# A change to a kernel

A Trainium2 kernel in raw Bass. Each change is traced through the code before it is run; then its result is given, and at the end why.

## The inputs

From the reference program:

~~~python
D_MODEL = 1024
BATCH = 1
SEQ = 512
DEPTH = 1
HEAD_DIM = 64
A_HEADS = 6
A_BRANCHES = ((128, 1), (512, 4), (2048, 16))
B_HEADS = 4
B_KEY_DIM = 32
B_VAL_DIM = 64
B_GATE_RANK = 16
B_GATE_TAU = 16.0
B_CHUNK = 16
C_HEADS = 6
C_BLOCK = 256
C_TOPK = 3
C_QCHUNK = 16
REL_BUCKETS = 32
REL_MAX_DIST = 2048
D_FF = 4 * D_MODEL
EPS = 1e-6
NEG_INF = -1e30
A_WIDTH = A_HEADS * HEAD_DIM
B_QK = B_HEADS * B_KEY_DIM
B_WIDTH = B_HEADS * B_VAL_DIM
C_WIDTH = C_HEADS * HEAD_DIM
MIX_WIDTH = A_WIDTH + B_WIDTH + C_WIDTH
IN_SIZES = (A_WIDTH, A_WIDTH, A_WIDTH, B_QK, B_QK, B_WIDTH, B_WIDTH, B_GATE_RANK, C_WIDTH, C_WIDTH, C_WIDTH)
IN_WIDTH = sum(IN_SIZES)
DEPTH_2 = 2
GRID_W = 64
CTX_LEN = 256
MLA_HEADS = 8
QK_NOPE = 64
QK_ROPE = 32
V_HEAD = 64
Q_LORA = 384
KV_LORA = 256
AXIS_ROPE = QK_ROPE // 2
ROPE_BASE = 10000.0
Q_BLOCK = 128
FNET_GROUPS = 4
FNET_GROUP_W = 64
FNET_W = FNET_GROUPS * FNET_GROUP_W
HYENA_W = 256
HYENA_CONV = 3
FILTER_EMB = 33
FILTER_ORDER = 64
OFF_Q = 0
def setup_inputs(seed=0):
    out = dict(first_inputs(seed))
    for name, value in second_inputs(seed + 1).items():
        if name != "x":
            out[name + "_2"] = value
    return out
def setup_inputs(seed=0):
    import zlib
    import numpy as np
    out = dict(_drawn_inputs(seed))
    spreads = {}
    factors = {'norm1_w': 3.53,
     'gla_b_a': 3.81,
     'gla_norm_w': 8.0,
     'norm2_w': 3.112,
     'final_norm_w': 2.7,
     'ctx_2': 4.752,
     'norm1_g_2': 3.416,
     'q_norm_g_2': 8.0,
     'kv_norm_g_2': 8.0,
     'hy_conv_b_2': 8.0,
     'hy_b1_2': 7.602,
     'hy_freq_2': 8.0,
     'hy_b2_2': 5.654,
     'norm2_g_2': 4.334}
    for name, (base, spread) in spreads.items():
        noise = np.random.default_rng([zlib.crc32(name.encode()), seed]).standard_normal(out[name].shape)
        drawn = base * np.exp(spread * noise) if base else spread * noise
        out[name] = __import__('jax').numpy.asarray(drawn.astype(out[name].dtype))
    for name, factor in factors.items():
        out[name] = (out[name] * factor).astype(out[name].dtype)
    return out
~~~

## The kernel

This version passes the check below. Parts that the changes do not touch are left out, as marked.

~~~python
import math
from contextlib import ExitStack
import numpy as np
import concourse.bass as bass
from concourse import mybir
F32 = mybir.dt.float32
F32R = mybir.dt.float32r
ALU = mybir.AluOpType
ACT = mybir.ActivationFunctionType
AX = mybir.AxisListType
P = 128
D = 1024
KT = D // P
S = 512
SC = 256
T2 = S + SC
DH = 64
EPS = 1e-6
A_HEADS = 6
B_HEADS, B_DK, B_DV, B_RANK, B_CHUNK, B_TAU = 4, 32, 64, 16, 16, 16.0
C_HEADS = 6
NCHUNK = S // B_CHUNK
# ... lines 23 to 26 left out
NOPE, ROPE = 64, 32
# ... lines 28 to 36 left out
STRIP = 640
def rel_bucket(n):
    n = np.maximum(n, 0)
    exact = REL_BUCKETS // 2
    logv = (np.log(np.maximum(n, 1).astype(np.float32) / exact) / np.float32(math.log(REL_MAX / exact)))
    large = np.minimum(exact + (logv * (REL_BUCKETS - exact)).astype(np.int32), REL_BUCKETS - 1)
    return np.where(n < exact, n, large)
def shape_constants():
    f64 = np.float64
    c = {}
    c["ident"] = np.eye(P)
    c["row"] = np.tile(np.arange(11) == 5, (P, 1)).astype(f64)
# ... lines 49 to 55 stand in the diff
    c["bucket_of"][:REL_BUCKETS] = np.arange(REL_BUCKETS)[:, None] == rel_bucket(dist)[None, :]
    times = (dist <= 128) * 1.0 + (dist % 4 == 0) + (dist % 16 == 0)
    log_a = np.where((dist >= 0) & (times > 0), np.log(np.maximum(times, 1)), NEG)
    c["log_reach"] = np.zeros((P, STRIP))
    c["log_reach"][:A_HEADS] = log_a
    c["log_reach"][A_HEADS:A_HEADS + C_HEADS] = np.where(dist >= 0, 0.0, NEG)
    inv = (np.float32(10000.0) ** (-np.arange(0, 16, 2, dtype=np.float32) / 16)).astype(np.float32)
    tok = np.arange(S)
    ang = np.concatenate([(tok // 64).astype(np.float32)[:, None] * inv, (tok % 64).astype(np.float32)[:, None] * inv], 1)
    j = np.arange(ROPE)
    which = j // 16 * 8 + j % 8
    c["rope"] = np.tile(np.cos(ang)[:, which].T, (P // ROPE, 1))
    c["rope_sin"] = np.tile(np.sin(ang)[:, which].T, (P // ROPE, 1))
    first_half = np.where(np.arange(P) % 16 < 8, 1.0, -1.0)
    c["sign"] = np.stack([-first_half, first_half], 1)
    g = np.arange(P)
    same = g[:, None] // 64 == g[None, :] // 64
# ... lines 73 to 80 stand in the diff
    return np.ascontiguousarray(table.reshape(k // P, P, m).transpose(1, 0, 2).reshape(P, -1))
def sequence_tables():
    out = {}
    for L, name in ((S, "x"), (SC, "c")):
        t = np.arange(L)
# ... lines 86 to 102 left out
        ang = (np.float32(2.0 * math.pi) * t.astype(np.float32)[:, None] / np.float32(L) * fr).astype(np.float32)
# ... lines 104 to 114 left out
    flat, at = [], {}
    for k, rows in out.items():
        at[k] = (len(flat), len(rows), rows[0].shape[1])
# ... lines 118 to 123 left out
    plan, at = {}, 0
# ... lines 125 to 138 left out
        self.sems, self.counts, self.at = {}, {}, {}
# ... lines 140 to 143 left out
    def did(self, name, key):
        name, part = PART_OF.get(name, (name, None))
        key = key if part is None else (part, key)
        assert (name, key) not in self.at, (name, key)
        self.counts[name] = self.counts.get(name, 0) + 1
        self.at[name, key] = self.counts[name]
        return self.sem(name), 1
    def when(self, name, key):
        name, part = PART_OF.get(name, (name, None))
        key = key if part is None else (part, key)
        return self.sem(name), (self.known[name, key] if self.known else 1)
# ... lines 155 to 157 left out
    def did(self):
        self.total += 16
        return self.sem, 16
def build(nc, dr, out_t, plan, known):
    with ExitStack() as top:
        led = Ledger(nc, top, known)
        did, when = led.did, led.when
# ... lines 165 to 177 left out
        C = {n: keep("c_" + n, [P, CONST_W[n]]) for n in CONSTS if n not in ("bucket_of", "log_reach", "rope_sin")}
# ... lines 179 to 188 left out
        def place(name, shape, offset, dtype=F32):
            assert arena + offset + 4 * int(np.prod(shape[1:])) <= nc.sbuf_usable_end, name
            return nc.alloc_sbuf_tensor_at(name, shape, dtype, offset=arena + offset)
        HS_1 = place("normed_1", [P, 2, KT, S], 0, F32R)
        V = place("values", [P, S // P, D], 32768)
# ... lines 194 to 196 left out
        bucket_of = place("c_bucket_of", [P, STRIP], 70656)
        log_reach = place("c_log_reach", [P, STRIP], 73216)
# ... lines 199 to 201 left out
                 [again(f"att_prob_odd_{i}", [(i + 1) * P], kept, at)
                  for i, (kept, at) in enumerate((("s_fw1", 0), ("c_dft64", 0), ("s_fw3", 4 * S), ("c_rope", 0)))]]
        ST = [place("strips_0", [P, S], 86016), place("strips_1", [P, S], 88064), again("strips_2", [S], "s_fw3"), B_[:, 4, :]]
        cond_in = place("cond_in", [P, 3, 2 * KT], 86016)
        att_st = place("att_stat", [P, 8, 4], 110784)
# ... lines 207 to 214 stand in the diff
        gla["state"] = beside("state", [NCHUNK, DH], 0)
        mix_6, mix_7 = tile("mix_6", 7), tile("mix_7", 8)
        HS_T1 = place("mix_split_1", [P, 2, KT, S], 0, F32R)
        G1 = place("hidden_1", [P, 2, 2 * GROUP, S], 32768, F32R)
        act_tmp_1 = place("hidden_tmp_1", [P, 2, S], 65536)
# ... lines 220 to 238 left out
        VH = place("v_heads", [P, 2, MH * 2 * DH], 73760, F32R)
# ... lines 240 to 259 left out
        psum = top.enter_context(nc.psum_tensor("psum", [P, 8, 512], F32))
# ... lines 261 to 268 left out
        def bank(b, w=512, n=1):
            if n == 1:
                return psum[:, b, 0:w]
            return psum[:, b:b + 2, :].rearrange("p b w -> p (b w)")[:, 0:w]
# ... lines 273 to 279 left out
        bank_of = {}
# ... lines 281 to 314 left out
        MOD_LATE = [(t, half) for half in range(2) for t in range(48)]
# ... lines 316 to 326 left out
        def in1_kept(i, b):
            dst, src = in1_home(i), psum[:, b, :]
            if i not in [q for q, _ in PAIRS]:
                return dst, src
            dst, src = (x.rearrange("p (b c) -> p b c", c=P) for x in (dst, src))
            return dst[:, :, ::-1], src
# ... lines 333 to 338 left out
            return IN1[BEFORE + u] if BEFORE + u < len(IN1) else None
        GATE, VT, PAIR, KTOK, U_AT, CARRY, GATES, ROOTS = 4, 14, 18, 50, 53, 81, (105, 113), 102
        SPLIT_MIX = {113: 0, 114: 1, 115: 2, 116: 5, 117: 6, 118: 3, 119: 4}
        OUT_ORDER, OUT_CUTS = [0, 1, 2, 5, 6, 3, 4, 7], (2, 4, 6, 7)
        def gap_step(h):
            s = (h - PAIR + 3) // 2
            return s if (h - PAIR) % 2 and 0 <= s < B_CHUNK else None
        def u_step(h):
            g, r = divmod(h - U_AT, 6)
            return 4 * g + r if 0 <= g < 4 and r < 4 else None
        def u_taken(h):
            g, r = divmod(h - U_AT, 6)
            return g if 0 <= g < 4 and r == 4 else None
        def carry_step(h):
            return divmod(h - CARRY, 8) if 0 <= h - CARRY < 16 else None
        def carry_after(h, n):
            pr, r = divmod(h - CARRY - 7 - n, 8)
            return pr if r == 0 and 0 <= pr < 2 else None
        def prob_columns(u, i):
            x = att_pt[u % 2]
            if i == 0:
                return x[:, 0:P].unsqueeze(1)[:, :, ::-1]
# ... lines 361 to 453 left out
        def tensor_program(pe):
# ... lines 455 to 528 left out
            def product_as_made(tag, tiles, x, ranges, x_ready, evac, bs, at, order=range(KT), places=None, ends=True):
                for k in range(KT + 1):
                    if k < KT:
                        pe.wait_ge(*when(*x_ready(k)[0]))
                    for parts, kk in ((((0, 0), (1, 0)), k), (((0, 1),), k - 1)):
# ... lines 534 to 537 left out
                        for (i, _), b, load in zip(tiles, bs, at):
# ... lines 539 to 543 left out
                            for part_w, part_x in parts:
                                for r, (lo, hi) in enumerate(ranges):
                                    to, c = (r, 0) if places is None else places[r]
# ... lines 547 to 645 left out
            def project_values(half, banks):
                for t in range(4):
                    bank_of["v1", half, t] = banks[t]
                for s in range(4):
                    j = split_at[use_load("w_v1", (half, s), split=True)]
                    pe.wait_ge(*when(lo_of(j), j))
                    for jj in range(2):
# ... lines 653 to 659 left out
                        if jj:
                            m.then_inc(*did("gemm", ("v1", half, s)))
# ... lines 662 to 665 left out
            def linear_at(h):
                def home(step):
                    b = bank_of["gla", step] = take(1, "gla")
                    wait_bank(b)
                    return b
                if h == GATE:
                    b = home("gate")
                    pe.wait_ge(*when(*in1_keep(16)))
                    m = pe.matmul(bank(b), small["w_a2"][0:B_RANK, :], B_[0:B_RANK, 4, :], start=True, stop=True)
                    m.then_inc(*did("gla_pe", "gate"))
                    freed[b] = [("gla_vec", "z")]
                if h in (VT, VT + 2):
                    f = (h - VT) // 2
                    b = home(("vt", f))
                    for t in range(4):
                        pe.wait_ge(*when("in1_vec" if t % 2 else "in1_act", ("v", 0, t)))
                        m = pe.transpose(psum[:, b, t * P:(t + 1) * P], V[:, t, f * P:(f + 1) * P], C["ident"][:, :])
                    m.then_inc(*did("gla_pe", ("vt", f)))
                    freed[b] = [("gla_vec" if f else "gla_act", ("vt", f))]
                if PAIR <= h < PAIR + 2 * B_CHUNK:
                    s, pr = divmod(h - PAIR, 2)
                    n = NCHUNK * (B_CHUNK - s)
                    b = home(("pairs", s, pr))
                    pe.wait_ge(*when("gla_pool", ("qk_decay", s)))
                    m = pe.matmul(bank(b, n), C["spread"][64 * pr:64 * pr + 64, :], gla["decays"][64 * pr:64 * pr + 64, s % 2, 0:n],
                                  start=True, stop=True)
                    m.then_inc(*did("gla_pe", ("pairs", s, pr)))
                    freed[b] = [("gla_vec", ("times_v", s, pr))]
                if h == KTOK:
                    b = home("ktok")
                    pe.wait_ge(*when("gla_pool", "k_end"))
                    for t in range(4):
                        m = pe.transpose(psum[:, b, t * P:(t + 1) * P], gla["kt"][:, t * P:(t + 1) * P], C["ident"][:, :])
                    m.then_inc(*did("gla_pe", "ktok"))
                    freed[b] = [("gla_act", "ktok")]
                if u_step(h) is not None:
                    i = u_step(h)
                    t, hd = divmod(i, B_HEADS)
# ... lines 704 to 712 stand in the diff
                if carry_step(h) is not None:
                    pr, part = carry_step(h)
                    b = home(("carried", pr)) if part == 0 else bank_of["gla", ("carried", pr)]
                    if part + pr == 0:
                        pe.wait_ge(*when("gla_vec", ("state", NCHUNK - 1)))
                        pe.wait_ge(*when("gla_pool", "q_in"))
                    for n in range(max(1, 4 * part), 4 * part + 4):
                        for hd in (2 * pr, 2 * pr + 1):
                            r0 = 64 * (hd % 2)
                            m = pe.matmul(psum[r0:r0 + DH, b, n * B_CHUNK:(n + 1) * B_CHUNK], gla["state"][32 * hd:32 * hd + 32, n - 1, :],
                                          gla["eb"][32 * hd:32 * hd + 32, n * B_CHUNK:(n + 1) * B_CHUNK], start=True, stop=True)
                    if part == 7:
                        m.then_inc(*did("gla_pe", ("carried", pr)))
                        freed[b] = [("gla_vec", ("whole", pr))]
                if carry_after(h, 4) is not None:
                    pr = carry_after(h, 4)
                    b = home(("mean", pr))
                    pe.wait_ge(*when("gla_vec", ("square", pr)))
                    m = pe.matmul(bank(b), C["mean64"][:, :], gla["vT"][:, pr, :], start=True, stop=True)
                    m.then_inc(*did("gla_pe", ("mean", pr)))
                    freed[b] = [("gla_vec", ("mean", pr))]
            def logits(n):
                p, i = ATT[n][0] // 2, ATT[n][1]
                bs = [take(1, "row") for _ in range(2)]
# ... lines 737 to 740 left out
                for j, b in enumerate(bs):
                    bank_of["att", "logits", n + j] = b
                    q, keys = (QK[64 * j:64 * j + DH, p % 2, side, :] for side in range(2))
# ... lines 744 to 756 left out
            def values(p):
# ... lines 758 to 761 left out
                if p == 0:
                    for half in range(2):
                        for t in range(4):
                            pe.wait_ge(*when("in1_vec" if t % 2 else "in1_act", ("v", half, t)))
# ... lines 766 to 1308 left out
        def vector_program(ve):
# ... lines 1310 to 1351 left out
            def normed_steps(tag, HS, ranges, gain, shift, what="spread", at=0):
# ... lines 1353 to 1382 left out
                        ve.scalar_tensor_tensor(out=x[:, a:z], in0=x[:, a:z], scalar=gain(t), in1=bank(bank_of[tag, "spread"] + r, z - a),
                                                op0=ALU.mult, op1=ALU.mult).then_inc(*did(tag + "_vec", ("scaled", t, r)))
# ... lines 1385 to 1415 left out
            def late_modulation():
                yield
                for n, (t, half) in enumerate(MOD_LATE):
                    if n % 2 == 0:
                        yield
                    if t == 0:
                        ve.wait_ge(late_cond_sem, 32 * (half + 1))
# ... lines 1423 to 1442 left out
            def strips_at(h):
                if h == 3:
                    ve.wait_ge(*when("strips_pe", "rows"))
                    ve.tensor_tensor(bias_rows[0:NH, :], bank(2, STRIP, 2)[0:NH, :], log_reach[0:NH, :], ALU.add).then_inc(*did("strips_vec", "rows"))
            def linear_at(h):
                Bc, la, kt, eb, VT_, ACC, D1, E_ = (gla[n] for n in ("b", "la", "kt", "eb", "vT", "acc", "decays", "mul"))
                ST_ = gla["state"]
                Q = B_[:, 0, :]
                if h == GATE:
                    ve.wait_ge(*when("gla_pe", "gate"))
                    ve.tensor_scalar(la[:, :], bank(bank_of["gla", "gate"]), vec("gla_b"), None, ALU.add).then_inc(*did("gla_vec", "z"))
                    ve.wait_ge(*when(*in1_keep(6)))
                    ve.tensor_scalar(Q, Q, B_DK ** -0.5, None, ALU.mult).then_inc(*did("gla_vec", "q_scaled"))
                if h == GATE + 2:
                    ve.wait_ge(*when("gla_act", "softplus"))
                    ve.scalar_tensor_tensor(out=la[:, :], in0=la[:, :], scalar=0.0, in1=eb[:, :], op0=ALU.min, op1=ALU.subtract).then_inc(*did("gla_vec", "log_gate"))
                    ve.wait_ge(*when("gla_vec", "log_gate"))
                    ve.tensor_scalar(la[:, :], la[:, :], 1.0 / B_TAU, None, ALU.mult).then_inc(*did("gla_vec", "log_decay"))
                    ve.wait_ge(*when("gla_vec", "log_decay"))
                    ve.wait_ge(inputs_rest.sem, REST)
                    ve.tensor_tensor_scan(Bc[:, :], C["not_first"][:, :], la[:, :], 0.0, ALU.mult, ALU.add).then_inc(*did("gla_vec", "b"))
                if h == VT + 3:
                    ve.wait_ge(*when("gla_pe", ("vt", 1)))
                    ve.tensor_copy(VT_[:, 1, :], bank(bank_of["gla", ("vt", 1)])).then_inc(*did("gla_vec", ("vt", 1)))
                if PAIR <= h < PAIR + 2 * B_CHUNK:
                    s, pr = divmod(h - PAIR, 2)
                    w, n = B_CHUNK - s, NCHUNK * (B_CHUNK - s)
                    b = bank_of["gla", ("pairs", s, pr)]
                    ve.wait_ge(*when("gla_pe", ("pairs", s, pr)))
                    if s == 0:
                        ve.wait_ge(*when("gla_act", ("vt", 0)))
                        ve.wait_ge(*when("gla_vec", ("vt", 1)))
                        ve.tensor_tensor(ACC[:, pr, :], bank(b), VT_[:, pr, :], ALU.mult).then_inc(*did("gla_vec", ("times_v", s, pr)))
                    else:
                        ve.wait_ge(*when("gla_vec", ("add", s - 1, pr) if s > 1 else ("times_v", 0, pr)))
                        ve.tensor_tensor(cut(E_[:, pr, :], s), bank(b, n).rearrange("p (c w) -> p c w", w=w), ch(VT_[:, pr, :])[:, :, 0:w],
                                         ALU.mult).then_inc(*did("gla_vec", ("times_v", s, pr)))
                        ve.wait_ge(*when("gla_vec", ("times_v", s, pr)))
# ... lines 1481 to 1483 left out
                if s is not None:
                    j, w = s % 2, B_CHUNK - s
                    if s > 1:
                        ve.wait_ge(*when("gla_pe", ("pairs", s - 2, 1)))
                    elif s == 0:
                        ve.wait_ge(*when("gla_vec", "b"))
                        ve.wait_ge(*when("n1_pool", ("lo", KT - 1, 0)))
                        ve.wait_ge(*when("n1_vec", ("lo", KT - 2, 0)))
                    ve.tensor_tensor(cut(D1[:, j, :], s), ch(Bc[:, :])[:, :, s:], ch(Bc[:, :])[:, :, 0:w], ALU.subtract).then_inc(*did("gla_vec", ("gap", s)))
                if u_taken(h) is not None:
                    t = u_taken(h)
                    ve.wait_ge(*when("gla_pe", ("u", 4 * t + 3)))
                    for n in range(8 * t, 8 * t + 8):
                        u = psum[:, bank_of["gla", ("u", t)], n % 8 * DH:(n % 8 + 1) * DH]
                        if n == 0:
                            ve.wait_ge(*when("gla_vec", ("add", B_CHUNK - 1, 1)))
                            ve.tensor_copy(ST_[:, 0, :], u).then_inc(*did("gla_vec", ("state", 0)))
                            continue
                        if n == 1:
                            ve.wait_ge(*when("gla_act", "decay"))
                        ve.wait_ge(*when("gla_vec", ("state", n - 1)))
                        ve.scalar_tensor_tensor(out=ST_[:, n, :], in0=ST_[:, n - 1, :], scalar=gla["dec"][:, n:n + 1], in1=u, op0=ALU.mult,
                                                op1=ALU.add).then_inc(*did("gla_vec", ("state", n)))
                if carry_after(h, 1) is not None:
                    pr = carry_after(h, 1)
                    ve.wait_ge(*when("gla_pe", ("carried", pr)))
                    ve.wait_ge(*when("gla_vec", ("add", B_CHUNK - 1, pr)))
                    ve.tensor_tensor(ACC[:, pr, B_CHUNK:], psum[:, bank_of["gla", ("carried", pr)], B_CHUNK:], ACC[:, pr, B_CHUNK:], ALU.add).then_inc(*did("gla_vec", ("whole", pr)))
                    ve.wait_ge(*when("gla_vec", ("whole", pr)))
                    ve.tensor_tensor(VT_[:, pr, :], ACC[:, pr, :], ACC[:, pr, :], ALU.mult).then_inc(*did("gla_vec", ("square", pr)))
                if carry_after(h, 5) is not None:
                    pr = carry_after(h, 5)
                    ve.wait_ge(*when("gla_pe", ("mean", pr)))
                    ve.tensor_scalar(VT_[:, pr, :], bank(bank_of["gla", ("mean", pr)]), EPS, None, ALU.add).then_inc(*did("gla_vec", ("mean", pr)))
                if h in (ROOTS + 2, ROOTS + 3):
                    pr = h - ROOTS - 2
                    ve.wait_ge(*when("gla_act", ("root", pr)))
                    ve.scalar_tensor_tensor(out=VT_[:, pr, :], in0=VT_[:, pr, :], scalar=vec("gla_norm", pr), in1=ACC[:, pr, :], op0=ALU.mult,
                                            op1=ALU.mult).then_inc(*did("gla_vec", ("normed", pr)))
                if h - 2 in GATES:
                    pr = GATES.index(h - 2)
                    x = (la, kt)[pr]
                    ve.wait_ge(*when("gla_pool", ("gate_one", pr)))
                    ve.reciprocal(x[:, :], x[:, :]).then_inc(*did("gla_vec", ("gate_inverse", pr)))
                if h - 4 in GATES:
                    pr = GATES.index(h - 4)
                    ve.wait_ge(*when("gla_pool", ("gate", pr)))
                    ve.wait_ge(*when("gla_vec", ("normed", pr)))
                    ve.tensor_tensor(B_[:, 2 + pr, :], (la, kt)[pr][:, :], VT_[:, pr, :], ALU.mult).then_inc(*did("gla_vec", ("mix", pr)))
# ... lines 1533 to 1552 left out
            def prob_t(n):
# ... lines 1554 to 1559 left out
                ve.tensor_copy(prob_columns(u, i), bank(bank_of["att", "turn", n], (i + 1) * P).rearrange("p (t q) -> p t q", q=P)).then_inc(*did("att_vec", ("probT", n)))
            def mix(p):
# ... lines 1562 to 1564 left out
                ve.tensor_copy(mix_1(p if p < 3 else p + 2), two(bank(bank_of["att", "values", p]))).then_inc(*did("att_vec", ("mix", p)))
# ... lines 1566 to 2036 left out
            def attention_2(l):
# ... lines 2038 to 2048 left out
                    ve.tensor_tensor(QH[64:96, h % 3, 0:S], x, C["rope"][m:m + 32, :], ALU.mult).then_inc(*did(tag + "_vec", ("q_cos", h)))
# ... lines 2050 to 2062 left out
                            ve.tensor_copy(q_turn[:, lo:hi], psum[:, bank_of[tag, "rope", p, r], 0:hi - lo]).then_inc(*did(tag + "_vec", ("rope", p, r)))
# ... lines 2064 to 2102 left out
                def mix(hv):
                    u, n0 = halves[hv]
                    h, q = units[u][0], units[u][1] + items[n0][1] * P
                    r0 = 64 * (h % 2)
# ... lines 2107 to 2148 left out
        def scalar_program(ac):
            at = [0]
            def split_hi(upto):
                while at[0] <= upto and at[0] < len(loads):
# ... lines 2153 to 2160 left out
                    ac.copy(WS[:, j % SPLIT_RING, 0, 0:w], ring_of(i, 0, w)).then_inc(*did("split_hi", j))
            def stage(name, index):
                split_hi(load_at[name, index] + AHEAD)
            def fetch(dst, src, group):
                ac.dma_start(dst, src).then_inc(*group.did())
            def square(tag, n, src, dsts, a, z, gain=1.0):
# ... lines 2167 to 2169 left out
                ac.activation(dst[:, a:z], src[:, a:z], ACT.Square, scale=gain).then_inc(*did(tag + "_act", ("square", n)))
            def root(tag, nt, n, factor=1, c=0):
                ac.wait_ge(*when(tag + "_pe", "sums"))
                ac.activation(sum_rows(nt, c), psum[0:nt, bank_of[tag, "sums"], 0:P], ACT.Sqrt, bias=vec("eps", 0 if factor == 1 else 1, nt),
                              scale=factor / n).then_inc(*did(tag + "_act", ("root", c)))
            def square_part(norm, n, p):
# ... lines 2176 to 2178 left out
                ac.activation(SQ[:, min(n, 1), a:z], X[:, n, a:z], ACT.Square, scale=1.0).then_inc(*did(square_tag(norm, n, p) + "_act", ("square", n)))
# ... lines 2180 to 2186 left out
            def root_table(n, x=None):
                ac.activation(rs[:, 0:1], vec("eps") if x is None else x, ACT.Sqrt).then_inc(*did("table_act", n))
# ... lines 2189 to 2191 left out
            def normed_steps(tag, HS, ranges, shift, at=0):
                for t in range(KT):
                    for r, (a, z) in enumerate(ranges):
                        tmp, hi = scaled_at(tag, t, a, z), HS[:, 0, t, a - at:z - at]
                        ac.wait_ge(*when(tag + "_vec", ("scaled", t, r)))
                        if shift is None:
                            ac.copy(hi, tmp).then_inc(*did(tag + "_act", ("hi", t, r)))
                            continue
                        ac.activation(hi, tmp, ACT.Identity, bias=shift(t, r), scale=1.0).then_inc(*did(tag + "_act", ("hi", t, r)))
                        if t % 2:
                            if t > 1:
                                ac.wait_ge(*when(tag + "_pool", ("lo", t - 2, r)))
                            ac.activation(SQF[:, a:z], tmp, ACT.Identity, bias=shift(t, r), scale=1.0).then_inc(*did(tag + "_act", ("whole", t, r)))
                    yield
            def linear_at(h):
                Bc, la, kt, eb, VT_, D1 = (gla[n] for n in ("b", "la", "kt", "eb", "vT", "decays"))
                if h == GATE + 1:
                    ac.wait_ge(*when("gla_vec", "z"))
                    ac.activation(eb[:, :], la[:, :], ACT.Abs).then_inc(*did("gla_act", "abs"))
                    ac.wait_ge(*when("gla_act", "abs"))
                    ac.activation(eb[:, :], eb[:, :], ACT.Exp, scale=-1.0).then_inc(*did("gla_act", "exp"))
                    ac.wait_ge(*when("gla_act", "exp"))
                    ac.activation(eb[:, :], eb[:, :], ACT.Ln, bias=1.0).then_inc(*did("gla_act", "softplus"))
                if h == GATE + 4:
                    ac.wait_ge(*when("gla_vec", "b"))
                    ac.activation(gla["dec"][:, :], ch(Bc[:, :])[:, :, B_CHUNK - 1], ACT.Exp).then_inc(*did("gla_act", "decay"))
                    ac.activation(eb[:, :], Bc[:, :], ACT.Exp).then_inc(*did("gla_act", "exp_b"))
                if h == GATE + 5:
                    ac.wait_ge(*when("gla_pool", "to_end"))
                    ac.activation(kt[:, :], kt[:, :], ACT.Exp).then_inc(*did("gla_act", "exp_to_end"))
                if h == VT + 1:
                    ac.wait_ge(*when("gla_pe", ("vt", 0)))
                    ac.copy(VT_[:, 0, :], bank(bank_of["gla", ("vt", 0)])).then_inc(*did("gla_act", ("vt", 0)))
                s = gap_step(h)
                if s is not None:
                    j, n = s % 2, NCHUNK * (B_CHUNK - s)
                    ac.wait_ge(*when("gla_vec", ("gap", s)))
# ... lines 2229 to 2235 stand in the diff
                        ac.activation(VT_[:, pr, :], VT_[:, pr, :], ACT.Ln).then_inc(*did("gla_act", ("log", pr)))
                    for pr in range(2):
                        ac.wait_ge(*when("gla_act", ("log", pr)))
                        ac.activation(VT_[:, pr, :], VT_[:, pr, :], ACT.Exp, scale=-0.5).then_inc(*did("gla_act", ("root", pr)))
                if h in GATES:
                    pr = GATES.index(h)
                    ac.wait_ge(*when(*in1_keep((8, 9)[pr])))
                    if pr == 0:
                        ac.wait_ge(*when("gla_pe", ("u", 15)))
                    ac.activation((la, kt)[pr][:, :], B_[:, 2 + pr, :], ACT.Exp, scale=-1.0).then_inc(*did("gla_act", ("gate_exp", pr)))
            def split_mix_1(t):
                if t in (3, 4):
                    ac.wait_ge(*when("gla_vec", ("mix", t - 3)))
                else:
                    p = t if t < 3 else t - 2
                    ac.wait_ge(*when("att_act" if p % 2 else "att_vec", ("mix", p)))
                if t == 0:
                    ac.wait_ge(*when("gemm", ("in1", IN1[-1])))
                ac.copy(two(HS_T1[:, 0, t, :]), mix_1(t)).then_inc(*did("mix1_act", ("hi", t)))
            def exps(n):
# ... lines 2256 to 2258 left out
                ac.activation(x[:, :], x[:, :], ACT.Exp, bias=att_st[:, n % 8, 0:1], scale=1.0,
                              accum_out=att_st[:, n % 8, 1:2]).then_inc(*did("att_act", ("exp", n)))
            def prob(n):
# ... lines 2262 to 2264 left out
                ac.activation(x[:, :], x[:, :], ACT.Identity, scale=att_st[:, n % 8, 3:4]).then_inc(*did("att_act", ("prob", n)))
            def prob_t(n):
# ... lines 2267 to 2272 left out
                ac.copy(prob_columns(u, i), bank(bank_of["att", "turn", n], (i + 1) * P).rearrange("p (t q) -> p t q", q=P)).then_inc(*did("att_act", ("probT", n)))
            def mix(p):
# ... lines 2275 to 2277 left out
                ac.copy(mix_1(p if p < 3 else p + 2), two(bank(bank_of["att", "values", p]))).then_inc(*did("att_act", ("mix", p)))
            def mixers():
# ... lines 2280 to 2297 left out
                def keep(i):
                    if IN1.index(i) % 2 == 0:
# ... lines 2300 to 2302 left out
                        ac.copy(*in1_kept(i, bank_of["in1", i])).then_inc(*did("in1_act", ("keep", i)))
# ... lines 2304 to 2308 left out
                ac.activation(cond_in[:, 1, :], cond_in[:, 0, :], ACT.Exp, scale=-1.0).then_inc(*did("cond_act", "exp"))
# ... lines 2310 to 2315 left out
                for half in range(2):
                    for s in range(4):
                        stage("w_v1", (half, s))
                        half_tick()
                        if s == 3:
                            ac.wait_ge(*when("gemm", ("v1", half, 3)))
                            for t in (0, 2):
                                ac.copy(V[:, t, half * 512:(half + 1) * 512], bank(bank_of["v1", half, t])).then_inc(*did("in1_act", ("v", half, t)))
# ... lines 2324 to 2515 left out
            def in_projection_2(l):
# ... lines 2517 to 2522 left out
                def evac(i):
                    _, kind, j = IN2[i]
                    for r, (a, z) in enumerate(in2_span(l, i)):
                        ps = psum[:, bank_of[tag, i] + r, 0:z - a]
                        if kind == "conv":
                            ac.wait_ge(*when("gemm", (tag, i)))
                            ac.activation(U[:, j, a:z], ps, ACT.Identity, bias=vecs[:, cb + j:cb + j + 1],
                                          scale=vecs[:, cw + 6 + j:cw + 7 + j]).then_inc(*did(tag + "_act", ("conv", j, r)))
# ... lines 2531 to 2614 left out
            def attention_2(l):
# ... lines 2616 to 2621 left out
                def make_pair(p):
# ... lines 2623 to 2625 left out
                    for r, (lo, hi) in enumerate(RG):
                        ac.wait_ge(*when(tag + "_pe", ("q", p, r)))
                        for h in (2 * p, 2 * p + 1):
                            if h > 2:
                                ac.wait_ge(*when(tag + "_pe", ("logits", last_logits[h - 3])))
                            half = psum[64 * (h % 2):64 * (h % 2) + 64, bank_of[tag, "q", p, r], 0:hi - lo]
# ... lines 2632 to 2693 left out
            def block_2(l):
# ... lines 2695 to 2698 left out
                else:
                    normed_split("n3", HS_2X, X1, shift)
                    ac.wait_ge(*when("n3_pe", ("final", 0)))
                    ac.copy(final_rows[:, :], bank(bank_of["n3", "final"])).then_inc(*did("n3_act", "final"))
# ... lines 2703 to 2713 left out
        def gpsimd_program(po):
# ... lines 2715 to 2730 left out
            def normed_steps(tag, HS, ranges, shift, at=0):
                for t in range(KT):
                    for r, (a, z) in enumerate(ranges if t % 2 else ()):
                        po.wait_ge(*when(tag + "_act", ("hi" if shift is None else "whole", t, r)))
# ... lines 2735 to 2753 left out
            def linear_at(h):
                Bc, la, kt, eb, D1 = (gla[n] for n in ("b", "la", "kt", "eb", "decays"))
                if h == GATE + 4:
                    last_b = ch(Bc[:, :])[:, :, B_CHUNK - 1:B_CHUNK].broadcast_to([P, NCHUNK, B_CHUNK])
                    po.wait_ge(*when("gla_vec", "b"))
                    po.tensor_tensor(ch(kt[:, :]), last_b, ch(Bc[:, :]), ALU.subtract).then_inc(*did("gla_pool", "to_end"))
                if h == GATE + 5:
                    po.wait_ge(*when("gla_act", "exp_b"))
                    po.tensor_tensor(eb[:, :], eb[:, :], B_[:, 0, :], ALU.mult).then_inc(*did("gla_pool", "q_in"))
                if h == GATE + 6:
                    po.wait_ge(*when("gla_act", "exp_to_end"))
                    po.wait_ge(*when(*in1_keep(7)))
                    po.tensor_tensor(kt[:, :], kt[:, :], B_[:, 1, :], ALU.mult).then_inc(*did("gla_pool", "k_end"))
                s = gap_step(h)
                if s is not None:
                    j, w = s % 2, B_CHUNK - s
                    x = cut(D1[:, j, :], s)
                    po.wait_ge(*when("gla_act", ("decay", s)))
# ... lines 2772 to 2787 stand in the diff
                    po.wait_ge(*when("gla_act", ("gate_exp", pr)))
                    po.tensor_scalar(x[:, :], x[:, :], 1.0, None, ALU.add).then_inc(*did("gla_pool", ("gate_one", pr)))
                if h - 3 in GATES:
                    pr = GATES.index(h - 3)
                    x = (la, kt)[pr]
                    po.wait_ge(*when("gla_vec", ("gate_inverse", pr)))
                    po.tensor_tensor(x[:, :], x[:, :], B_[:, 2 + pr, :], ALU.mult).then_inc(*did("gla_pool", ("gate", pr)))
# ... lines 2795 to 2798 left out
            def mixers():
# ... lines 2800 to 2815 left out
                for half in range(2):
# ... lines 2817 to 2915 left out
            def attention_2(l):
# ... lines 2917 to 2927 left out
                if l == 0:
                    po.memset(QH[96:128, :, S:T2], 0.0).then_inc(*did(tag + "_pool", "no_turn"))
                    for h in range(MH):
                        m = 32 * (h % 4)
                        po.wait_ge(*when(tag + "_pool", ("q_context", h - 1) if h else "no_turn"))
                        po.wait_ge(*when(tag + "_vec", ("rope", h // 4 * 2, 1)))
# ... lines 2934 to 2965 left out
        def sync_program(sy):
            at = [0]
            def fill(upto):
                while at[0] <= upto and at[0] < len(loads):
# ... lines 2970 to 2978 left out
                    src = dr[name][index % 1000] if name == "tables" else dr[name][index[0]] if name == "w_uv" else dr[name][index]
                    sy.dma_start(ring_of(i, 0, w), src if w == SLOT else src[:, 0:w]).then_inc(ring_sem[i % RING], 16)
# ... lines 2981 to 2987 left out
                sy.dma_start(X[:, 2 * i:2 * i + 2, 0:S], dr["x_t"][:, 2 * i:2 * i + 2, :]).then_inc(x_sem[i], 16)
            fill(2)
            sy.dma_start(cond_in[:, 0, :].rearrange("p (v j) -> p v j", v=2), dr["cond"].rearrange("v (p j) -> p v j", p=P)).then_inc(cond_in_sem, 16)
            for name in ("rel_bias", "w_a2"):
                sy.dma_start(small[name][0:small_rows[name], :], dr[name]).then_inc(*inputs_rest.did())
# ... lines 2993 to 2999 stand in the diff
            sy.wait_ge(rows_sem, 16)
            sy.wait_ge(cond_saved_sem, 16)
            for u in range(NH):
                strip = bass.AP(tensor=ROWS.tensor, offset=ROWS.offset + u * STRIP, ap=[[1, P], [1, S]])
                if u > 1:
                    fill(load_at["w_in1", IN1[min(BEFORE + u, len(IN1) - 1)]] + AHEAD)
                if u == 3:
                    sy.wait_ge(*when("gla_pe", "gate"))
# ... lines 3008 to 3012 left out
            for v in range(2):
                sy.dma_start(cond[:, v, :], COND[v:v + 1, :].broadcast_to([P, D])).then_inc(mod_cond, 16)
# ... lines 3015 to 3024 left out
            for n, (t, half) in enumerate(MOD_LATE):
                if n % 2 == 0:
                    fill(places[n // 2 + 1] + RING)
                if t == 0:
                    if half:
                        sy.wait_ge(*when("late_vec", ("dot", n - 1)))
                    for v in range(2):
                        sy.dma_start(late_cond[:, v, :], COND[v:v + 1, 512 * half:512 * half + 512].broadcast_to([P, 512])).then_inc(late_cond_sem, 16)
                if n > 2:
                    sy.wait_ge(*when("late_vec", ("dot", n - 3)))
                sy.dma_start(late_ring[:, n % 3, :], dr["w_mod"][1, t][:, 512 * half:512 * half + 512]).then_inc(late_sem[n % 3], 16)
# ... lines 3036 to 3107 left out
        at, n = VEC[name]
# ... lines 3109 to 3124 left out
def kernel(**inputs):
    import concourse.bacc as bacc
    from concourse.bass_utils import run_bass_kernel_spmd as run
    arrays, at = lay_out({k: np.asarray(v) for k, v in inputs.items()})
    def blank():
        nc = bacc.Bacc("TRN2", target_bir_lowering=False, num_devices=1)
        dr = {n: nc.dram_tensor("in_" + n, a.shape, F32, kind="ExternalInput").ap() for n, a in arrays.items()}
        return nc, dr, nc.dram_tensor("out_t", (P, KT, S), F32, kind="ExternalOutput").ap()
# ... lines 3133 to 3138 left out
~~~

## The check

Each version is built for the chip and then run in the instruction-level simulator with its race detector on. The run must end, and the outputs must be finite and agree with the reference within bounds. A version can fail by a data race, a semaphore race, a deadlock, NaN or inf, wrong values, a read of memory that it has not written, or a refusal by the build. The simulator fills memory that was never written with NaN and refuses most reads of bytes that still belong to an earlier tile.

## Change 1, to the kernel above

~~~diff
--- before.py
+++ after.py
@@ -49,7 +49,7 @@
     two = (np.arange(P)[:, None] // 32 % 2) == (np.arange(P)[None, :] // 64)
     c["spread"] = two.astype(f64)
     c["mean64"] = (np.arange(P)[:, None] // 64 == np.arange(P)[None, :] // 64) / 64.0
-    c["in_chunk"] = (np.arange(P)[:, None] // B_CHUNK == np.arange(P // B_CHUNK)[None, :]).astype(f64)
+    c["chunk_side"] = (np.arange(P)[:, None] // B_CHUNK % 2 == np.arange(2)[None, :]).astype(f64)
     c["not_first"] = np.tile((np.arange(S) % B_CHUNK != 0).astype(f64), (P, 1))
     dist = S - 1 - np.arange(STRIP)
     c["bucket_of"] = np.zeros((P, STRIP))
@@ -73,8 +73,8 @@
     a = 2 * np.pi * ((g[:, None] % 64) * (g[None, :] % 64) % 64) / 64
     c["dft64"] = np.concatenate([np.cos(a) * same, np.sin(a) * same], 1)
     return {k: v.astype(np.float32) for k, v in c.items()}
-CONSTS = ["ident", "row", "spread", "mean64", "in_chunk", "not_first", "bucket_of", "log_reach", "rope", "rope_sin", "sign", "dft64"]
-CONST_W = {"ident": P, "row": 11, "spread": P, "mean64": P, "in_chunk": P // B_CHUNK, "not_first": S,
+CONSTS = ["ident", "row", "spread", "mean64", "chunk_side", "not_first", "bucket_of", "log_reach", "rope", "rope_sin", "sign", "dft64"]
+CONST_W = {"ident": P, "row": 11, "spread": P, "mean64": P, "chunk_side": 2, "not_first": S,
            "bucket_of": STRIP, "log_reach": STRIP, "rope": S, "rope_sin": S, "sign": 2, "dft64": 2 * P}
 def slots_of(table):
     k, m = table.shape
@@ -207,8 +207,7 @@
         tile = lambda name, i, n=1: place("gla_" + name, [P, n, S] if n > 1 else [P, S], 92352 + 2048 * i)
         gla = {"b": place("gla_b", [P, S], 90176), "dec": place("gla_dec", [P, NCHUNK], 92224), "la": tile("la", 0), "kt": tile("kt", 1),
                "eb": tile("eb", 2), "vT": tile("vT", 3, 2), "acc": tile("acc", 5, 2)}
-        gla["ktok"] = place("gla_ktok", [P, 4, P], 92352)
-        gla["vm"] = [gla["vT"][:, 0, :], gla["vT"][:, 1, :], gla["kt"][:, :]]
+        gla["ktok"] = [place("gla_ktok", [P, 4, P], 92352), gla["kt"][:, :].rearrange("p (t c) -> p t c", c=P)]
         beside = lambda name, shape, at: nc.alloc_sbuf_tensor_at("gla_" + name, [P, *shape], F32, offset=squares_at + at)
         gla["decays"] = beside("decays", [2, S], 0)
         gla["mul"] = beside("mul", [2, S], 4096)
@@ -704,9 +703,11 @@
                     if i == 0:
                         pe.wait_ge(*when("gla_act", "ktok"))
                     b = home(("u", t)) if hd == 0 else bank_of["gla", ("u", t)]
-                    pe.wait_ge(*when("gla_pool", ("vm", i)))
-                    m = pe.matmul(psum[32 * hd:32 * hd + 32, b, :], gla["ktok"][:, t, 32 * hd:32 * hd + 32], gla["vm"][i % 3],
-                                  start=True, stop=True)
+                    for side in range(2):
+                        for r in range(4):
+                            d, c = (r + hd) % B_HEADS, 2 * r + side
+                            m = pe.matmul(psum[32 * d:32 * d + 32, b, c * DH:(c + 1) * DH], gla["ktok"][side][32 * r:32 * r + 32, t, 32 * d:32 * d + 32],
+                                          V[32 * r:32 * r + 32, t, d * DH:(d + 1) * DH], start=True, stop=True)
                     m.then_inc(*did("gla_pe", ("u", i)))
                     if hd == B_HEADS - 1:
                         freed[b] = [("gla_vec", ("state", 8 * t + 7))]
@@ -2229,7 +2230,10 @@
                     ac.activation(D1[:, j, 0:n], D1[:, j, 0:n], ACT.Exp).then_inc(*did("gla_act", ("decay", s)))
                 if h == KTOK + 1:
                     ac.wait_ge(*when("gla_pe", "ktok"))
-                    ac.copy(gla["ktok"][:, :, :].rearrange("p t c -> p (t c)"), bank(bank_of["gla", "ktok"])).then_inc(*did("gla_act", "ktok"))
+                    for side in range(2):
+                        m = ac.activation(gla["ktok"][side][:, :, :].rearrange("p t c -> p (t c)"), bank(bank_of["gla", "ktok"]), ACT.Identity,
+                                          scale=C["chunk_side"][:, side:side + 1])
+                    m.then_inc(*did("gla_act", "ktok"))
                 if h == ROOTS:
                     for pr in range(2):
                         ac.wait_ge(*when("gla_vec", ("mean", pr)))
@@ -2772,16 +2776,6 @@
                     po.tensor_tensor(x, x, ch(B_[:, 0, :])[:, :, s:], ALU.mult).then_inc(*did("gla_pool", ("q_decay", s)))
                     po.wait_ge(*when("gla_pool", ("q_decay", s)))
                     po.tensor_tensor(x, x, ch(B_[:, 1, :])[:, :, 0:w], ALU.mult).then_inc(*did("gla_pool", ("qk_decay", s)))
-                if u_step(h + 2) is not None:
-                    i = u_step(h + 2)
-                    t, hd = divmod(i, B_HEADS)
-                    if i > 2:
-                        po.wait_ge(*when("gla_pe", ("u", i - 3)))
-                    else:
-                        po.wait_ge(*when("gla_pe", "ktok") if i == 2 else when("gla_vec", ("times_v", B_CHUNK - 1, 1)))
-                    src = V[:, t, hd * DH:(hd + 1) * DH].unsqueeze(1).broadcast_to([P, P // B_CHUNK, DH])
-                    po.tensor_tensor(gla["vm"][i % 3].rearrange("p (n v) -> p n v", v=DH), src,
-                                     C["in_chunk"][:, :].unsqueeze(2).broadcast_to([P, P // B_CHUNK, DH]), ALU.mult).then_inc(*did("gla_pool", ("vm", i)))
                 if h - 1 in GATES:
                     pr = GATES.index(h - 1)
                     x = (la, kt)[pr]
@@ -2993,7 +2987,7 @@
             sy.dma_start(bucket_of[:, :], dr["c_bucket_of"]).then_inc(*inputs_strips.did())
             sy.dma_start(log_reach[:, :], dr["c_log_reach"]).then_inc(*inputs_strips.did())
             fill(4)
-            for n in ("in_chunk", "sign", "not_first", "spread", "mean64"):
+            for n in ("chunk_side", "sign", "not_first", "spread", "mean64"):
                 sy.dma_start(C[n][:, :], dr["c_" + n]).then_inc(*inputs_rest.did())
             sy.dma_start(small["fw2"][0:small_rows["fw2"], :], dr["fw2"]).then_inc(*inputs_rest.did())
             fill(load_at["w_in1", filler(1)])
~~~

### Trace

1. The hunks in order.
- Constants: `in_chunk` [128, 8] becomes `chunk_side` [128, 2], equal to 1 where `p // 16 % 2 == side`.
- `CONSTS`/`CONST_W`: the name changes and the width becomes 2.
- Placement: `gla["ktok"]` becomes two buffers. `ktok[0]` sits at 92352, the bytes of `la`. `ktok[1]` is a view of `gla["kt"]`. `gla["vm"]` is removed.
- TensorE u step: the `("vm", i)` wait goes. One K=128, N=512 matmul becomes 8 matmuls of K=32, M=32, N=64 into bank `b`, with operands at partitions `32 * r` and outputs at partitions `32 * d`.
- ScalarE at `KTOK + 1`: one copy becomes two Identity activations scaled by `chunk_side`, with one increment on the second.
- GpSimd: the `vm` block is removed with its waits.
- Sync: the DMA name changes, and the count on `inputs_rest` stays the same.

2. Arithmetic. In the old code, chunk n of token tile t gave U[n] = sum over tokens p with p // 16 = n of ktok[p, key] · V[p, val], stored at columns n·64. In the new code, row group r holds tokens 32r..32r+31, which are chunks 2r and 2r+1. `chunk_side[:, side]` zeroes the other chunk in the key operand, and `c = 2 * r + side` is the chunk. The sums agree.

3. Coverage of the bank for one t.
- hd = 0: r = 0..3 gives d = 0, 1, 2, 3.
- hd = 1: d = 1, 2, 3, 0.
- hd = 3: d = 3, 0, 1, 2.

Over hd = 0..3 each pair (r, d) occurs once, and with two sides all 4 × 8 blocks (d, c) are written once. The reader `psum[:, bank, n % 8 * DH:...]` waits on `("u", 4 * t + 3)`, the last matmul for that t. The Trainium skill, "TensorE: Matmul & The Clock Gate", states that matmuls start and end in program order, so this increment covers all 32 writes. Nothing unwritten is read.

4. Written-bits. Every matmul has `start=True, stop=True`. Each one clears the bits of its bank × quadrant, leaves the data, and overwrites only its own 64 columns. Nothing accumulates across matmuls, so earlier blocks keep their values.

5. Operand legality. Stationary `ktok[side][32r:32r+32, t, 32d:32d+32]` and moving `V[32r:32r+32, t, d*64:(d+1)*64]` share start partition 32r, one of 0, 32, 64 or 96. The output starts at 32d. The TensorE page permits tile positions at 0/32/64/96 when they match the operand start partitions. All operands are fp32. The activation's scale is a [128, 1] fp32 SBUF operand, which is legal, and its PSUM input is one bank.

6. Overwriting `kt` with `ktok[1]`. The last readers of `kt` are the four transposes at `KTOK`. The activations follow `ac.wait_ge(*when("gla_pe", "ktok"))`, whose increment is on the last transpose. GpSimd's `k_end` write precedes those transposes through `pe.wait_ge(... "k_end")`. The later writers are the gate activations into `la` (h = 105) and `kt` (h = 113). The first waits on `("u", 15)`, and the second follows that wait in ScalarE's stream. Both hazards are closed.

7. One increment for two activations. `m.then_inc` is on the side 1 activation. The two activations write different buffers and only read the bank, so they have no hazard between them. TensorE's wait at i = 0 and the release `freed[b] = [("gla_act", "ktok")]` both need side 0 finished too. ScalarE's queue is strict FIFO, but completion order for it is not stated beyond that. This stays a small open point.

8. First read of `chunk_side`. It is loaded under `inputs_rest`. VectorE does `ve.wait_ge(inputs_rest.sem, REST)` before the scan that posts `"b"`, and ScalarE waits on `("gla_vec", "b")` at `GATE + 4` = 8, well before h = 51. The number of DMAs is unchanged, so `REST` still holds.

9. Reads of `V` by TensorE. d ≤ 3 gives columns 0..255, which are in half 0. At h = 14 TensorE waits on `("v", 0, t)` for t = 0..3. The writes are ordered. Later reuse of offset 32768 by `G1` is in lines left out.

10. Waits removed with the GpSimd block.
- `("u", i - 3)`, `"ktok"` and `("times_v", 15, 1)` only guarded the `vm` writes, which are gone.
- The `vm` writes into `vT` and the u matmuls' reads of `vT` are gone, so `square` into `VT_` has fewer predecessors.
- No `("vm", i)` wait remains, so no wait is orphaned.

11. PSUM bank and row tiles. Can the eight back-to-back matmuls collide? For hd = 0 the issue order is:
- side 0: (row 0, quadrant 0), (32, 1), (64, 2), (96, 3)
- side 1: the same four pairs, at columns +64.

All eight write the one bank `b`, from four different row tiles, with no semaphore between them. The TensorE page says matmuls in different row groups run concurrently, a few nanoseconds apart. The Trainium skill, "PSUM — Partial Sum Buffer", quotes the vendor: different column tiles may share a bank at once, but different row tiles may not, and software must synchronise them. Under the strict form of that rule, the pair r = 0 and r = 1 already conflicts at h = 53.

12. Does the rotation `d = (r + hd) % 4` close it? The same page measured the collision for different row tiles in one bank × quadrant, and found different quadrants of one bank clean for different engines. Within one hd, each quadrant is written by a single row tile, and the two sides share that tile. The passing carry step, with rows 32·hd and outputs at partitions 0 and 64 of one bank, passes with different row tiles in different quadrants. That resolves the strict form: separation by quadrant is accepted.

13. Across hd the pairing shifts. For i = 0, quadrant 1 is written by row 32 (matmuls 2 and 6), and quadrant 0 by row 0. For i = 1 at h = 54, the first matmul is row 0 into quadrant 1 of the same bank, and the fourth is row 96 into quadrant 0. So a different row tile now writes the same bank × quadrant. `home` runs only for hd == 0, and the `("vm", i)` wait is removed. The i = 0 increment `("u", 0)` is not waited on by TensorE in any printed line. In the old code every u matmul used row tile 0 with K = 128, so this pairing is new. Other attention work between h = 53 and h = 54 is in lines left out, and no printed wait orders the two writes. The same pattern recurs at i = 1→2 and 2→3, and for every t.

14. Weighing. Values, coverage, legality, the `kt` alias and the removed waits all close. The point in step 7 is minor. Step 13 leaves TensorE writes from different row tiles into one bank × quadrant with only queue order between them, first at h = 54. Only an intervening wait in unseen lines could order them. The forecast is a PSUM bank conflict reported as a data race.

Verdict before the run: it fails with a data race (chance of passing: 42 in 100).

### Result

The version failed with a data race.

~~~text
PsumBankConflict: PSUM bank conflict (core 0): PE WRITE(psum) and the earlier PE WRITE(psum) both use PSUM bank 2, partitions 32-63, and nothing orders them: the earlier instruction is PE instruction #560 and engine PE is only synchronized with PE instructions through #537. PSUM collision: two Tensor Engine matmuls from different row tiles (stationary operands at SBUF partitions 32 and 0, tiling mode 32x32) write the same PSUM bank quadrant (partitions 32-63 and 32-63) without ordering. The PE array runs different row tiles of one tiling mode concurrently; on trn2 this is NRT error 1004 (PSUM_COLLISION) at 4 or more fp32 columns per matmul and silently wrong sums at 1-2 columns.
Prior Instruction I-912 :  PE Matmult out=[dt.float32@psum_set+132288:[[4096, 32], [1, 64]]] in=[dt.float32@values_75_set+131136:[[4096, 32], [1, 64]], dt.float32@gla_kt_99_set+16416:[[512, 32], [1, 32]]] start_tensor_calc=True stop_tensor_calc=True tile_size=(32, 32) tile_position=(32, 32) 
Current Instruction I-920 :  PE Matmult out=[dt.float32@psum_set+132096:[[4096, 32], [1, 64]]] in=[dt.float32@values_75_set+64:[[4096, 32], [1, 64]], dt.float32@gla_ktok_103_set+32:[[512, 32], [1, 32]]] start_tensor_calc=True stop_tensor_calc=True tile_size=(32, 32) tile_position=(0, 32) 
~~~

## Trying a fix

Step 13 found it: I-920 (u step 1, row tile 0) and I-912 (#560, u step 0, row tile 32) write bank 2, partitions 32-63, while PE is synchronized only through #537. Steps with `hd > 0` must wait for the preceding step's increment; `home` covers `hd == 0`.

~~~diff
--- before.py
+++ after.py
@@ -704,4 +704,6 @@
                         pe.wait_ge(*when("gla_act", "ktok"))
                     b = home(("u", t)) if hd == 0 else bank_of["gla", ("u", t)]
+                    if hd:
+                        pe.wait_ge(*when("gla_pe", ("u", i - 1)))
                     for side in range(2):
                         for r in range(4):
~~~

The increment of `("u", i - 1)` sits on the last of its eight matmuls, and matmuls complete in program order, so the wait orders every changed row and quadrant pairing. Within a step each quadrant keeps one row tile. The increment precedes the wait on the same engine, so no deadlock arises, and no count changes. What remains is a hidden fault around the single `ktok` increment or later reuse of `V`, which seems less likely than a pass. Chance of passing: 86 in 100.

The patched version passed the check.

The run confirms that waiting on `("u", i - 1)` orders the writes the checker tests; it was not run on a chip. The patch cures the fault by quadrant and gives up overlap between consecutive u steps of one bank. "must wait" is too strong, because separate banks per row tile would also do. "`home` covers `hd == 0`" rests on the left-out body of `wait_bank`.

## Why change 1 failed

The rule is the message's: row tiles of one tiling mode run concurrently and may not write one bank quadrant unordered. The Trainium skill, "PSUM — Partial Sum Buffer", measured that case. Before the change, a single K = 128 row tile made every u matmul, so queue order was enough. By that page a chip is harmed when such writes overlap: error 1004 at 4 or more columns, here 64 (not run).

The trace in hindsight. The forecast was right. Step 13 decided it and named the reported pair. It left room for a wait in left-out lines between h = 53 and h = 54; the message shows that nothing there orders the pair.

Step 12 leaned on the passing carry step. No conflict was reported inside i = 0, and the patched version passes with four row tiles in one bank within a step, so the checker goes by quadrant. The vendor's whole-bank rule of step 11 stays unsettled for the chip. Step 7's single increment also stands in the patched version, which settles nothing about the chip. Step 9 left the reuse by `G1` to unprinted lines; the patched version passed with it.

To carry over. When a K = 128 matmul is split into row tiles, list for each PSUM bank and quadrant which row tile writes it, across loop trips as well as within one. Two different row tiles of one tiling mode that write one quadrant of a bank need a TensorE wait or an explicit drain between them, or separate banks; separate quadrants of one bank satisfied the checker here.
